# A change to a kernel

A Trainium2 kernel in Tile. Each change is traced through the code before it is run; then its result is given, and at the end why.

## The inputs

From the reference program:

~~~python
D_MODEL = 1024
BATCH = 1
SEQ = 256
DEPTH = 2
D_MIX = 2 * D_MODEL
D_SSD = D_MIX // 2
SSD_HEAD_DIM = 64
SSD_HEADS = D_SSD // SSD_HEAD_DIM
SSD_GROUPS = 2
SSD_HEADS_PER_GROUP = SSD_HEADS // SSD_GROUPS
SSD_STATE = 128
SSD_CHUNK = 128
CONV_WIDTH = 4
D_CONV = D_SSD + 2 * SSD_GROUPS * SSD_STATE
D_SGU = D_MIX - D_SSD
SGU_HEAD_DIM = 128
SGU_HEADS = D_SGU // SGU_HEAD_DIM
SGU_CHUNK = 128
D_IN_PROJ = D_SSD + D_CONV + SSD_HEADS + 2 * D_SGU
D_FF = 3584
N_EXPERTS = 8
TOP_K = 2
N_DENSE = (DEPTH + 1) // 2
N_MOE = DEPTH // 2
EPS = 1e-6
kernel_name = 'hymba_style_ssd_gmlp_moe_trunk'
_drawn_inputs = setup_inputs
def setup_inputs(seed: int = 0) -> dict:
    key = jax.random.key(seed)
    ks = jax.random.split(key, 24)
    f32 = jnp.float32
    def nrm(k, shape, scale):
        return jax.random.normal(k, shape, f32) * scale
    def gain(k, shape):
        return 1.0 + 0.02 * jax.random.normal(k, shape, f32)
    dt0 = jnp.exp(jax.random.uniform(ks[5], (DEPTH, SSD_HEADS), f32, np.log(1e-3), np.log(1e-1)))
    dt_bias = dt0 + jnp.log(-jnp.expm1(-dt0))
    a_log = jnp.log(jax.random.uniform(ks[6], (DEPTH, SSD_HEADS), f32, 1.0, 16.0))
    return {
        'x': jax.random.normal(ks[0], (BATCH, SEQ, D_MODEL), f32),
        'norm_mix_g': gain(ks[1], (DEPTH, D_MODEL)),
        'w_in': nrm(ks[2], (DEPTH, D_MODEL, D_IN_PROJ), D_MODEL ** -0.5),
        'conv_w': nrm(ks[3], (DEPTH, CONV_WIDTH, D_CONV), CONV_WIDTH ** -0.5),
        'conv_b': nrm(ks[4], (DEPTH, D_CONV), 0.02),
        'dt_bias': dt_bias,
        'a_log': a_log,
        'd_skip': gain(ks[7], (DEPTH, SSD_HEADS)),
        'ssd_norm_g': gain(ks[8], (DEPTH, D_SSD)),
        'sgu_norm_g': gain(ks[9], (DEPTH, D_SGU)),
        'sgu_norm_b': nrm(ks[10], (DEPTH, D_SGU), 0.02),
        'w_spatial': nrm(ks[11], (DEPTH, SGU_HEADS, SGU_CHUNK, SGU_CHUNK), SGU_CHUNK ** -0.5),
        'b_spatial': gain(ks[12], (DEPTH, SGU_HEADS, SGU_CHUNK)),
        'sgu_out_g': gain(ks[13], (DEPTH, D_SGU)),
        'w_out': nrm(ks[14], (DEPTH, D_MIX, D_MODEL), D_MIX ** -0.5),
        'norm_ffn_g': gain(ks[15], (DEPTH, D_MODEL)),
        'ffn_w_gate': nrm(ks[16], (N_DENSE, D_MODEL, D_FF), D_MODEL ** -0.5),
        'ffn_w_up': nrm(ks[17], (N_DENSE, D_MODEL, D_FF), D_MODEL ** -0.5),
        'ffn_w_down': nrm(ks[18], (N_DENSE, D_FF, D_MODEL), D_FF ** -0.5),
        'moe_w_router': nrm(ks[19], (N_MOE, D_MODEL, N_EXPERTS), D_MODEL ** -0.5),
        'moe_w_gate': nrm(ks[20], (N_MOE, N_EXPERTS, D_MODEL, D_FF), D_MODEL ** -0.5),
        'moe_w_up': nrm(ks[21], (N_MOE, N_EXPERTS, D_MODEL, D_FF), D_MODEL ** -0.5),
        'moe_w_down': nrm(ks[22], (N_MOE, N_EXPERTS, D_FF, D_MODEL), D_FF ** -0.5),
        'final_norm_g': gain(ks[23], (D_MODEL,)),
    }
def setup_inputs(seed=0):
    import zlib
    import numpy as np
    out = dict(_drawn_inputs(seed))
    spreads = {}
    factors = {'d_skip': 2.914, 'sgu_norm_g': 4.143, 'sgu_norm_b': 2.927, 'final_norm_g': 2.905}
    for name, (base, spread) in spreads.items():
        noise = np.random.default_rng([zlib.crc32(name.encode()), seed]).standard_normal(out[name].shape)
        drawn = base * np.exp(spread * noise) if base else spread * noise
        out[name] = __import__('jax').numpy.asarray(drawn.astype(out[name].dtype))
    for name, factor in factors.items():
        out[name] = (out[name] * factor).astype(out[name].dtype)
    return out
~~~

## The kernel

This version passes the check below.

~~~python
from contextlib import ExitStack, nullcontext
import concourse.bass as bass
import concourse.tile as tile
from concourse import mybir
from concourse._compat import with_exitstack
F32 = mybir.dt.float32
F32R = mybir.dt.float32r
BF16 = mybir.dt.bfloat16
I32 = mybir.dt.int32
AF = mybir.ActivationFunctionType
ALU = mybir.AluOpType
AX = mybir.AxisListType
PSUM = bass.MemoryType.PSUM
P = 128
T = 256
DM = 1024
DFF = 3584
NE = 8
DEPTH = 2
EPS = 1e-6
RW = 96
SILU = 3
MUL = 1
EV = 3
WARM = 48
PRIO = 400
URGENT = 1500
C_XS = 1024
C_BC = 2048
C_DT = 2560
C_U = 2576
C_V = 3600
class Trunk:
    def __init__(self, ctx, tc, a, out, taps=None):
        self.ctx, self.tc, self.nc, self.a, self.out = ctx, tc, tc.nc, a, out
        self.taps = taps or {}
        ctx_pool = lambda **k: ctx.enter_context(tc.tile_pool(**k))
        self.cp = ctx_pool(name="const", bufs=1)
        self.rp = ctx_pool(name="raw", bufs=1)
        self.wp = ctx_pool(name="split", bufs=1)
        self.ps = ctx_pool(name="psum", bufs=4, space=PSUM)
        self.slots, self.order, self.splits = [], [], []
        self.add_slots(self.rp, "raw", 2)
        self.n = 0
    def name(self, s):
        self.n += 1
        return f"{s}{self.n}"
    def tap(self, key, t):
        if key in self.taps:
            self.nc.gpsimd.dma_start(self.taps[key], t)
    def bank(self, tag="ps"):
        return self.ps.tile([P, 512], F32, tag=tag, name=self.name(tag))
    def constants(self, tp):
        nc, cp = self.nc, self.cp
        d = tp.tile([P, P], I32, name="diff")
        nc.gpsimd.iota(d, pattern=[[1, P]], base=0, channel_multiplier=-1)
        self.ident = cp.tile([P, P], F32, name="ident")
        nc.vector.tensor_scalar(self.ident, d, 0.0, None, op0=ALU.is_equal)
        self.le = cp.tile([P, P], F32, name="le")
        nc.vector.tensor_scalar(self.le, d, 0.0, None, op0=ALU.is_ge)
        self.lt = tp.tile([P, P], F32, name="lt")
        nc.vector.tensor_scalar(self.lt, d, 0.0, None, op0=ALU.is_gt)
        self.gt_r = cp.tile([P, P], F32R, name="gt")
        nc.vector.tensor_scalar(self.gt_r, d, 0.0, None, op0=ALU.is_lt)
        self.ones_r = cp.tile([P, P], F32R, name="ones")
        nc.vector.tensor_scalar(self.ones_r, d, -float(2 * P), None, op0=ALU.is_gt)
        self.gt, self.ones = self.gt_r.bitcast(F32), self.ones_r.bitcast(F32)
        s = tp.tile([P, P], I32, name="sloti")
        nc.gpsimd.iota(s, pattern=[[1, P]], base=1, channel_multiplier=0)
        self.slot = cp.tile([P, P], F32, name="slot")
        nc.vector.tensor_copy(self.slot, s)
        self.pair = cp.tile([48, 16], F32, name="pair")
        nc.vector.tensor_add(self.pair, self.ident[0:48, 0:16], self.ident[0:48, 32:48])
        self.lt_b = cp.tile([P, P], BF16, name="lt_b")
        nc.vector.tensor_copy(self.lt_b, self.lt)
        self.ones_b = cp.tile([P, P], BF16, name="ones_b")
        nc.vector.memset(self.ones_b, 1.0)
        self.eps = cp.tile([P, 1], F32, name="eps")
        nc.vector.memset(self.eps, EPS)
        self.warm(AF.Sqrt, self.eps)
        self.keep_warm(WARM)
    def params(self, tp):
        nc, cp, a = self.nc, self.cp, self.a
        rows = tp.tile([P, 2, P], F32, tag="cb", bufs=2, name="prow")
        nc.vector.memset(rows, 0.0)
        self.col = {}
        r = 0
        for key, k in (("ssd_norm_g", 8), ("sgu_out_g", 8), ("conv_b", 12), ("norm_ffn_g", 8)):
            n = 2 * k
            nc.sync.dma_start(rows[r:r + n, 0, :], a[key].rearrange("l (k p) -> (l k) p", p=P))
            self.col[key] = (0, r, k)
            r += n
        nc.sync.dma_start(rows[0:96, 1, :], a["conv_w"].rearrange("l w (k p) -> (l w k) p", p=P))
        sm = tp.tile([P, 3, 32], F32, tag="cb", bufs=2, name="smallbc")
        for i, key in enumerate(("dt_bias", "a_log", "d_skip")):
            nc.sync.dma_start(sm[:, i, :], a[key].rearrange("l h -> (l h)").partition_broadcast(P))
        return rows, sm
    def columns(self, rows, sm):
        nc, cp = self.nc, self.cp
        self.pcol = cp.tile([P, 2, P], F32, name="pcol")
        b = self.bank("acc")
        for i in range(2):
            nc.tensor.transpose(b[:, i * P:(i + 1) * P], rows[:, i, :], self.ident)
        nc.vector.tensor_copy(self.pcol, b[:, :2 * P].rearrange("p (a b) -> p a b", a=2))
        self.dtb = cp.tile([P, 32], F32, name="dtb")
        nc.vector.tensor_copy(self.dtb, sm[:, 0, :])
        self.ea = cp.tile([P, 32], F32, name="ea")
        nc.scalar.activation(self.ea, sm[:, 1, :], AF.Exp)
        self.dcol = cp.tile([P, 16], F32, name="dcol")
        dv = sm[:, 2, :].rearrange("p (x two) -> p x two", two=2)
        nc.vector.tensor_copy(self.dcol[0:64, :], dv[0:64, :, 0])
        nc.vector.tensor_copy(self.dcol[64:128, :], dv[64:128, :, 1])
    def pc(self, key, l, k):
        _, r, n = self.col[key]
        c = r + l * n + k
        return self.pcol[:, 0, c:c + 1]
    def cw(self, l, w, k):
        c = (l * 4 + w) * 12 + k
        return self.pcol[:, 1, c:c + 1]
    def bcast(self, pool, src, tag="bc", bufs=2, queue=None):
        t = pool.tile([P, DM], F32, tag=tag, bufs=bufs, name=self.name(tag))
        (queue or self.nc.gpsimd).dma_start(t, src.partition_broadcast(P))
        return t
    def next_gain(self, src, queue=None):
        self.gain = self.bcast(self.cp, src, "gain", 1, queue)
    def add_slots(self, pool, tag, n):
        self.slots += [(pool, f"{tag}{i}") for i in range(n)]
    def drop_slots(self, pool):
        self.slots = [s for s in self.slots if s[0] is not pool]
    def wload(self, view, k, c, pieces=1):
        slot = self.slots.pop(0)
        self.slots.append(slot)
        pool, tag = slot
        t = pool.tile([P, 4096], F32, tag=tag, name=self.name("raw"))
        t = t.rearrange("p (k c) -> p k c", k=k)
        for i in range(pieces):
            ks = slice(i * k // pieces, (i + 1) * k // pieces)
            self.nc.sync.dma_start(t[:, ks, :], view[:, ks, :])
        return t
    def load_cols(self, w, c0, pieces=1):
        return self.wload(w[:, c0:c0 + 512].rearrange("(k p) c -> p k c", p=P), 8, 512, pieces)
    def load_rows(self, w, r0, pieces=1):
        return self.wload(w[r0:r0 + 512, :].rearrange("(k p) c -> p k c", p=P), 4, 1024, pieces)
    def split(self, src, shape):
        nc = self.nc
        hi = self.wp.tile([P] + shape, F32R, tag="whi", bufs=4, name=self.name("whi"))
        lo = self.wp.tile([P] + shape, F32R, tag="wlo", bufs=4, name=self.name("wlo"))
        first, second = self.order.pop(0)() if self.order else (None, None)
        with self.tc.high_priority(offset=self.ahead):
            with self.behind(first):
                a = nc.scalar.copy(hi, src)
            with self.behind(second):
                b = nc.vector.tensor_sub(lo, src, hi.bitcast(F32))
        self.splits = self.splits[-3:] + [(a, b)]
        return hi, lo
    def behind(self, ins):
        return nullcontext() if ins is None else self.tc.issue_after(ins.ins)
    def subs_cols(self, raw):
        for j in range(4):
            hi, lo = self.split(raw[:, 2 * j:2 * j + 2, :], [2, 512])
            for kk in range(2):
                yield 2 * j + kk, hi[:, kk, :], lo[:, kk, :]
    def subs_rows(self, raw):
        for k in range(4):
            hi, lo = self.split(raw[:, k, :], [1024])
            yield k, hi, lo
    def mm3(self, out, sh, sl, mh, ml, start, stop, skip=False):
        mm = self.nc.tensor.matmul
        mm(out, sh, mh, start=start, stop=False, skip_group_check=skip)
        mm(out, sh, ml, start=False, stop=False, skip_group_check=skip)
        self.last_mm = mm(out, sl, mh, start=False, stop=stop, skip_group_check=skip)
        return self.last_mm
    def proj_T(self, raw, x, tag="ps"):
        xh, xl = x
        b = [self.bank(tag) for _ in range(2)]
        for k, hi, lo in self.subs_cols(raw):
            for f in range(4):
                self.mm3(b[f // 2][:, (f % 2) * T:(f % 2 + 1) * T],
                         hi[:, f * P:(f + 1) * P], lo[:, f * P:(f + 1) * P],
                         xh[:, k, :], xl[:, k, :],
                         start=(k == 0 and f % 2 == 0), stop=(k == 7), skip=True)
        return b
    def proj_tok(self, raw, x, ntok=2, tag="ps", by_token=False, between=None):
        xh, xl = x
        b = [self.bank(tag) for _ in range(ntok)]
        subs = self.subs_cols(raw)
        for group, toks in self.walk(subs, ntok, by_token):
            for t in toks:
                ts = slice(t * P, (t + 1) * P)
                if t == 1 and between is not None:
                    between()
                for k, hi, lo in group:
                    self.mm3(b[t], xh[:, k, ts], xl[:, k, ts], hi, lo, start=(k == 0), stop=(k == 7))
        return b
    @staticmethod
    def walk(subs, ntok, by_token):
        if by_token:
            yield list(subs), range(ntok)
        else:
            for s in subs:
                yield [s], range(ntok)
    def down(self, raw, x, k0, acc, first, last, ntok=2):
        xh, xl = x
        ns = [slice(n * 512, (n + 1) * 512) for n in range(2)]
        outer = [(t, range(2)) for t in range(ntok)] if last and ntok > 1 else None
        subs = self.subs_rows(raw)
        after = None
        for group in ([list(subs)] if outer else ([x] for x in subs)):
            for t, halves in outer or [(t, range(2)) for t in range(ntok)]:
                ts = slice(t * P, (t + 1) * P)
                with self.behind(after if outer else None):
                    for k, hi, lo in group:
                        for n in halves:
                            after = self.mm3(acc[t][n], xh[:, k0 + k, ts], xl[:, k0 + k, ts], hi[:, ns[n]], lo[:, ns[n]],
                                             start=(first and k == 0), stop=(last and k == 3))
    def split_psum(self, hi, lo, b):
        return self.nc.scalar.copy(hi, b), self.nc.vector.tensor_sub(lo, b, hi.bitcast(F32))
    def warm(self, func, after):
        j = self.cp.tile([P, 1], F32, tag="junk", name=self.name("junk"))
        self.nc.scalar.activation(j, after, func, scale=0.0, bias=self.ones[:, 0:1])
    def keep_warm(self, n):
        b = self.bank()
        for _ in range(n):
            self.nc.tensor.matmul(b[:, :P], self.ones_b, self.lt_b, start=True, stop=True)
    def rstd(self, pool, ss, n, name):
        r = pool.tile([P, 1], F32, tag="rstd", bufs=8, name=self.name(name))
        self.sqrt = self.nc.scalar.activation(r, ss, AF.Sqrt, bias=self.eps, scale=1.0 / n)
        self.nc.vector.reciprocal(r, r)
        return r
    def rstd_vec(self, pool, ss, n, name):
        nc = self.nc
        w = ss.shape[-1]
        t = [pool.tile([P, w], F32, tag=f"nw{i}", bufs=2, name=self.name(name)) for i in range(3)]
        x, y, z = t
        nc.vector.tensor_scalar(x, ss, 1.0 / n, EPS, op0=ALU.mult, op1=ALU.add)
        yi = y.bitcast(I32)
        nc.vector.tensor_scalar(yi, x.bitcast(I32), 1, None, op0=ALU.logical_shift_right)
        nc.vector.tensor_scalar(yi, yi, -1.0, float(0x5f3759df), op0=ALU.mult, op1=ALU.add)
        for _ in range(3):
            nc.vector.tensor_mul(z, y, y)
            nc.vector.scalar_tensor_tensor(z, z, -0.5, x, op0=ALU.mult, op1=ALU.mult)
            nc.vector.scalar_tensor_tensor(y, z, 1.5, y, op0=ALU.add, op1=ALU.mult)
        return y
    def rms_scale(self, pool, c, scratch):
        ss = pool.tile([P, 1], F32, tag="ss", bufs=4, name=self.name("ss"))
        self.nc.scalar.activation(scratch, self.h[:, c, :], AF.Square, accum_out=ss)
        return self.rstd(pool, ss, DM, "rn")
    def norm_T(self, pool, g, xh, xl, hn):
        sqrt, scale, (hi, lo) = self._norm_T(pool, g, xh, xl, hn, 0)
        added = []
        def add():
            added.append(self.rest(self.splits[-1][1]))
            return sqrt, lo
        self.order = [lambda: (sqrt, scale), add] + [lambda: (hi, added[0])] * 2
        return lambda: self._norm_T(pool, g, xh, xl, hn, 1, hi)
    def _norm_T(self, pool, g, xh, xl, hn, c, after=None):
        nc = self.nc
        with self.tc.high_priority(offset=URGENT):
            with self.behind(after):
                r = self.rms_scale(pool, c, hn[:, c, :])
            sqrt = self.sqrt
            scale = nc.vector.scalar_tensor_tensor(hn[:, c, :], self.h[:, c, :], r, g, op0=ALU.mult, op1=ALU.mult)
            for q in range(2):
                b = self.bank()
                for k in range(4):
                    kk = 4 * q + k
                    nc.tensor.transpose(b[:, k * P:(k + 1) * P], hn[:, c, kk * P:(kk + 1) * P], self.ident)
                bv = b.rearrange("p (k t) -> p k t", k=4)
                d = slice(4 * q, 4 * q + 4), slice(c * P, (c + 1) * P)
                last = self.split_psum(xh[:, d[0], d[1]], xl[:, d[0], d[1]], bv)
        return sqrt, scale, last
    def conv(self, mp, l, b, f0, dst):
        nc = self.nc
        acc = mp.tile([P, 2, T], F32, tag="cacc", bufs=2, name=self.name("cacc"))
        for i in range(2):
            k = f0 + i
            src = b[:, i * T:(i + 1) * T]
            nc.scalar.activation(acc[:, i, :], src, AF.Identity, scale=self.cw(l, 3, k), bias=self.pc("conv_b", l, k))
            for s in range(1, 4):
                nc.vector.scalar_tensor_tensor(acc[:, i, s:], src[:, :T - s], self.cw(l, 3 - s, k),
                                               acc[:, i, s:], op0=ALU.mult, op1=ALU.add)
        nc.scalar.activation(dst, acc, AF.Silu)
    def router(self, l, i):
        nc = self.nc
        self.wr = self.cp.tile([P, 7 * NE + RW], F32, name="wr")
        nc.vector.memset(self.wr[:, 8 * NE:], 0.0)
        wr = self.wr[:, 0:8 * NE].rearrange("p (k e) -> p k e", k=8)
        nc.gpsimd.dma_start(wr, self.a["moe_w_router"][i].rearrange("(k p) e -> p k e", p=P))
        _, r0, n = self.col["norm_ffn_g"]
        g = self.pcol[:, 0, r0 + l * n:r0 + l * n + n, None]
        nc.vector.tensor_tensor(wr, wr, g.to_broadcast([P, 8, NE]), op=ALU.mult)
    def softplus_dt(self, mp, l, b):
        nc = self.nc
        tl = lambda s: mp.tile([P, 2, 16], F32, tag=s, name=self.name(s))
        hb = lambda t: t[:, None, l * 16:(l + 1) * 16].to_broadcast([P, 2, 16])
        x, ab, u, den, s, s2, q, dt, da = (tl("dt" + str(i)) for i in range(9))
        nc.vector.tensor_add(x, b, hb(self.dtb))
        nc.vector.scalar_tensor_tensor(ab, x, -1.0, x, op0=ALU.mult, op1=ALU.max)
        nc.scalar.activation(u, ab, AF.Exp, scale=-1.0)
        nc.vector.tensor_scalar(den, u, 2.0, None, op0=ALU.add)
        nc.vector.reciprocal(den, den)
        nc.vector.tensor_mul(s, u, den)
        nc.vector.tensor_mul(s2, s, s)
        nc.vector.tensor_scalar(q, s2, 1.0 / 15.0, None, op0=ALU.mult)
        for k in (13, 11, 9, 7, 5, 3):
            nc.vector.scalar_tensor_tensor(q, q, 1.0 / k, s2, op0=ALU.add, op1=ALU.mult)
        nc.vector.scalar_tensor_tensor(q, q, 1.0, s, op0=ALU.add, op1=ALU.mult)
        nc.vector.tensor_scalar(dt, x, 0.0, None, op0=ALU.max)
        nc.vector.scalar_tensor_tensor(dt, q, 2.0, dt, op0=ALU.mult, op1=ALU.add)
        nc.vector.scalar_tensor_tensor(da, dt, -1.0, hb(self.ea), op0=ALU.mult, op1=ALU.mult)
        return dt, da
    def sum_sq(self, mp, y, c, ss_bank, col):
        nc = self.nc
        ys = y[:, :, c * P:(c + 1) * P]
        sq = mp.tile([P, 8, P], F32, tag="sq", bufs=1, name=self.name("sq"))
        nc.scalar.activation(sq, ys, AF.Square)
        red = mp.tile([P, P], F32, tag="red", bufs=2, name=self.name("red"))
        nc.vector.tensor_reduce(red, sq.rearrange("p k t -> p t k"), axis=AX.X, op=ALU.add)
        nc.tensor.matmul(ss_bank[:, col:col + 1], red, self.ones[:, 0:1], start=True, stop=True)
    def split_y(self, y, yh, yl, key, l):
        nc = self.nc
        for k in range(8):
            g = self.pc(key, l, k)
            nc.scalar.activation(yh[:, k, :], y[:, k, :], AF.Identity, scale=g)
            nc.vector.scalar_tensor_tensor(yl[:, k, :], y[:, k, :], g, yh[:, k, :].bitcast(F32),
                                           op0=ALU.mult, op1=ALU.subtract)
    def mixer(self, l, mp, sp):
        nc, a = self.nc, self.a
        w_in, w_out = a["w_in"][l], a["w_out"][l]
        big = lambda s, tag=None, bufs=1, dt=F32: mp.tile([P, 8, T], dt, tag=tag or s, bufs=bufs, name=self.name(s))
        xh, xl = (self.mx.tile([P, 8, T], F32R, tag=s, name=self.name(s)) for s in ("xh", "xl"))
        hn = mp.tile([P, 2, DM], F32, tag="u", name=self.name("hn"))
        raws = [self.load_cols(w_in, C_V, 4)]
        rows = self.params(sp) if l == 0 else None
        raws.append(self.load_cols(w_in, C_V + 512))
        dma = (nc.sync if l == 0 else nc.gpsimd).dma_start
        wd = sp.tile([P, 8, 16], F32, tag="wd", name=self.name("wd"))
        ws = sp.tile([P, 8, P], F32, tag="xde", name=self.name("ws"))
        bsp = sp.tile([P, 8, P], F32, tag="bsp", name=self.name("bsp"))
        vg, vb = (sp.tile([P, DM], F32, tag="bc", bufs=2, name=self.name("bc")) for _ in range(2))
        dma(ws, a["w_spatial"][l].rearrange("h i j -> i h j"))
        dma(wd, w_in[:, C_DT:C_DT + 16].rearrange("(k p) c -> p k c", p=P))
        dma(vg, a["sgu_norm_g"][l].partition_broadcast(P))
        dma(vb, a["sgu_norm_b"][l].partition_broadcast(P))
        dma(bsp, a["b_spatial"][l].partition_broadcast(P))
        if l:
            second = self.norm_T(sp, self.gain, xh, xl, hn)
        else:
            second = None
            for c in range(2):
                _, _, (hi, lo) = self._norm_T(sp, self.gain, xh, xl, hn, c)
                if c == 0:
                    self.order = [lambda after=(hi, lo): after]
        x = (xh, xl)
        v = sp.tile([P, 2, DM], F32, tag="hv", name=self.name("v"))
        def v_half(j):
            self.ahead = PRIO if l or j else 0
            b = self.proj_tok(raws[j], x, by_token=(l > 0 and j == 0), between=None if j else second)
            for t in range(2):
                nc.scalar.activation(v[:, t, 512 * j:512 * j + 512], b[t], AF.Gelu)
        v_half(0)
        self.next_gain(a["norm_ffn_g"][l])
        if rows is not None:
            self.columns(*rows)
        nc.gpsimd.affine_select(ws, ws, pattern=[[0, 8], [-1, P]], compare_op=ALU.is_ge, fill=0.0,
                                base=0, channel_multiplier=1)
        wsT = sp.tile([P, 8, P], F32, tag="wsT", name=self.name("wsT"))
        for q in range(2):
            b = self.bank("acc")
            with self.behind(self.last_mm):
                for i in range(4):
                    nc.tensor.transpose(b[:, i * P:(i + 1) * P], ws[:, 4 * q + i, :], self.ident)
            nc.vector.tensor_copy(wsT[:, 4 * q:4 * q + 4, :], b.rearrange("p (h i) -> p h i", h=4))
        v_half(1)
        mv = sp.tile([P, 2, 2], F32, tag="mv", name=self.name("mv"))
        for t in range(2):
            st = sp.tile([P, 2, 6], F32, tag="bst", bufs=2, name=self.name("bst"))
            for j in range(2):
                nc.vector.bn_stats(st[:, j, :], v[:, t, 512 * j:512 * j + 512])
            nc.vector.bn_aggr(mv[:, t, :], st)
        shift = sp.tile([P, 2], F32, tag="dt0", name=self.name("shift"))
        nc.vector.tensor_scalar(shift, mv[:, :, 0], -1.0, None, op0=ALU.mult)
        for t in range(2):
            nc.scalar.activation(v[:, t, :], v[:, t, :], AF.Identity, bias=shift[:, t:t + 1])
        r = self.rstd_vec(sp, mv[:, :, 1], 1.0, "rv")
        for t in range(2):
            nc.vector.scalar_tensor_tensor(v[:, t, :], v[:, t, :], r[:, t:t + 1], vg, op0=ALU.mult, op1=ALU.mult)
            nc.vector.tensor_add(v[:, t, :], v[:, t, :], vb)
        u = big("u")
        for c in range(2):
            cs = slice(c * P, (c + 1) * P)
            for q in range(2):
                b = self.bank("acc")
                for i in range(4):
                    hd = 4 * q + i
                    nc.tensor.matmul(b[:, i * P:(i + 1) * P], v[:, c, hd * P:(hd + 1) * P], wsT[:, hd, :], start=True, stop=True)
                nc.vector.tensor_add(u[:, 4 * q:4 * q + 4, cs], b.rearrange("p (h i) -> p h i", h=4), bsp[:, 4 * q:4 * q + 4, :])
        bcT = sp.tile([P, 4, T], F32, tag="bcT", name=self.name("bcT"))
        b = self.proj_T(self.load_cols(w_in, C_BC), x)
        for i in range(2):
            self.conv(sp, l, b[i], 8 + 2 * i, bcT[:, 2 * i:2 * i + 2, :])
        if l % 2:
            self.router(l, l // 2)
        xs = big("xs")
        xdt = sp.tile([P, 2, DM], F32, tag="xdt", name=self.name("xdt"))
        for j in range(2):
            b = self.proj_T(self.load_cols(w_in, C_XS + 512 * j), x)
            for i in range(2):
                f0 = 4 * j + 2 * i
                self.conv(sp, l, b[i], f0, xs[:, f0:f0 + 2, :])
        wdt = mp.tile([P, 8, P], F32R, tag="yh", name=self.name("wdt"))
        nc.gpsimd.memset(wdt.bitcast(F32), 0.0)
        self.split_psum(wdt[:, :, 0:16], wdt[:, :, 32:48], wd)
        b = self.bank("acc")
        for k in range(8):
            for n in range(2):
                nc.tensor.matmul(b[:, :T], wdt[:, k, :], x[n][:, k, :], start=(k + n == 0), stop=(k + n == 8))
        dtT = sp.tile([48, T], F32, tag="btok", name=self.name("dtT"))
        nc.vector.tensor_copy(dtT, b[0:48, :T])
        b = self.bank("acc")
        for t in range(2):
            nc.tensor.matmul(b[:, 16 * t:16 * t + 16], dtT[:, t * P:(t + 1) * P], self.pair, start=True, stop=True)
        dt, da = self.softplus_dt(sp, l, b[:, :32].rearrange("p (c h) -> p c h", c=2))
        sc = lambda s: sp.tile([P, 16, P], F32, tag="sc", bufs=2, name=self.name(s))
        dec = []
        dah = sp.tile([P, 2, 16], F32R, tag="dt1", name=self.name("dah"))
        dal = sp.tile([P, 2, 16], F32, tag="dt3", name=self.name("dal"))
        nc.scalar.copy(dah, da)
        nc.vector.tensor_sub(dal, da, dah.bitcast(F32))
        def seg(b, w, e, q):
            for n in range(2):
                m = e[q // 2][:, n, 4 * (q % 2):4 * (q % 2) + 4, :].rearrange("p h t -> p (h t)")
                nc.tensor.matmul(b, w, m, start=(n == 0), stop=(n == 1))
        btok = sp.tile([P, 2 * P], F32, tag="btok", name=self.name("btok"))
        cexp = None
        for c in range(2):
            cs = slice(c * P, (c + 1) * P)
            e = []
            for g in range(2):
                both = mp.tile([P, 2, 8, P], F32R, tag=("yh", "yl")[g], name=self.name("e"))
                nc.vector.tensor_tensor(both[:, 0], self.le[:, None, :].to_broadcast([P, 8, P]),
                                        dah.bitcast(F32)[:, c, 8 * g:8 * g + 8, None].to_broadcast([P, 8, P]), op=ALU.mult)
                for i in range(8):
                    nc.scalar.activation(both[:, 1, i, :], self.le, AF.Copy, scale=dal[:, c, 8 * g + i:8 * g + i + 1])
                e.append(both)
            d = sc("d")
            for q in range(4):
                b = self.bank("acc")
                seg(b, self.gt_r, e, q)
                nc.scalar.activation(d[:, 4 * q:4 * q + 4, :], b.rearrange("p (h t) -> p h t", h=4), AF.Exp)
            cb = sp.tile([P, 2, P], F32, tag="cb", bufs=2, name=self.name("cb"))
            b = self.bank("acc")
            for gr in range(2):
                nc.tensor.matmul(b[:, gr * P:(gr + 1) * P], bcT[:, gr, cs], bcT[:, 2 + gr, cs], start=True, stop=True)
            for gr in range(2):
                nc.vector.tensor_mul(cb[:, gr, :], b[:, gr * P:(gr + 1) * P], self.le)
                nc.vector.tensor_mul(d[:, 8 * gr:8 * gr + 8, :], d[:, 8 * gr:8 * gr + 8, :],
                                     cb[:, gr:gr + 1, :].to_broadcast([P, 8, P]))
            dec.append(d)
            if c == 1:
                cexp = sc("cexp")
                for q in range(4):
                    b = self.bank("acc")
                    seg(b, self.ones_r, e, q)
                    nc.scalar.activation(cexp[:, 4 * q:4 * q + 4, :], b.rearrange("p (h t) -> p h t", h=4), AF.Exp)
                for gr in range(2):
                    nc.vector.tensor_mul(cexp[:, 8 * gr:8 * gr + 8, :], cexp[:, 8 * gr:8 * gr + 8, :],
                                         bcT[:, 2 + gr:3 + gr, cs].to_broadcast([P, 8, P]))
            for q in range(2):
                b = self.bank("acc")
                for i in range(4):
                    nc.tensor.transpose(b[:, i * P:(i + 1) * P], xs[:, 4 * q + i, cs], self.ident)
                nc.vector.tensor_tensor(xdt[:, c, 512 * q:512 * q + 512].rearrange("p (h e) -> p h e", h=8),
                                        b.rearrange("p (h e) -> p h e", h=8),
                                        dt[:, c, 8 * q:8 * q + 8, None].to_broadcast([P, 8, 64]), op=ALU.mult)
            if c == 0:
                b = self.bank("acc")
                nc.tensor.matmul(b[:, :16], self.gt, da[:, 0, :], start=True, stop=True)
                dte = sp.tile([P, 16], F32, tag="dte", name=self.name("dte"))
                nc.scalar.activation(dte, b[:, :16], AF.Exp)
                b = self.bank("acc")
                for gr in range(2):
                    nc.tensor.transpose(b[:, gr * P:(gr + 1) * P], bcT[:, gr, cs], self.ident)
                nc.scalar.copy(btok, b[:, :2 * P])
                xde = sp.tile([P, DM], F32, tag="xde", name=self.name("xde"))
                nc.vector.tensor_tensor(xde.rearrange("p (h e) -> p h e", h=16),
                                        xdt[:, 0, :].rearrange("p (h e) -> p h e", h=16),
                                        dte[:, :, None].to_broadcast([P, 16, 64]), op=ALU.mult)
                prev = sp.tile([P, DM], F32, tag="prev", name=self.name("prev"))
                for gr in range(2):
                    b = self.bank("acc")
                    nc.tensor.matmul(b, btok[:, gr * P:(gr + 1) * P], xde[:, 512 * gr:512 * gr + 512], start=True, stop=True)
                    nc.scalar.copy(prev[:, 512 * gr:512 * gr + 512], b)
            for q in range(2):
                b = self.bank("acc")
                for i in range(4):
                    for j in range(2):
                        hd = 2 * (4 * q + i) + j
                        o = b[64 * j:64 * j + 64, i * P:(i + 1) * P]
                        hs = slice(hd * 64, hd * 64 + 64)
                        nc.tensor.matmul(o, xdt[:, c, hs], d[:, hd, :], start=True, stop=(c == 0))
                        if c == 1:
                            nc.tensor.matmul(o, prev[:, hs], cexp[:, hd, :], start=False, stop=True)
                for i in range(4):
                    f = 4 * q + i
                    nc.vector.scalar_tensor_tensor(xs[:, f, cs], xs[:, f, cs], self.dcol[:, l * 8 + f:l * 8 + f + 1],
                                                   b[:, i * P:(i + 1) * P], op0=ALU.mult, op1=ALU.add)
        return x, xs, u
    def mixer_out(self, l, mp, xpool, x, xs, u):
        nc, a = self.nc, self.a
        w_in, w_out = a["w_in"][l], a["w_out"][l]
        big = lambda s, tag=None, bufs=1, dt=F32: mp.tile([P, 8, T], dt, tag=tag or s, bufs=bufs, name=self.name(s))
        for j in range(2):
            b = self.proj_T(self.load_cols(w_in, C_U + 512 * j), x)
            for i in range(2):
                f0 = 4 * j + 2 * i
                ug = self.mb.tile([P, 2, T], F32, tag="zu", bufs=2, name=self.name("ug"))
                nc.scalar.activation(ug, b[i].rearrange("p (f t) -> p f t", f=2), AF.Gelu)
                nc.vector.tensor_mul(u[:, f0:f0 + 2, :], u[:, f0:f0 + 2, :], ug)
        gh, gl = big("gh", "yh", dt=F32R), big("gl", "yl", dt=F32R)
        self.split_y(u, gh, gl, "sgu_out_g", l)
        for j in range(2):
            b = self.proj_T(self.load_cols(w_in, 512 * j), x)
            for i in range(2):
                f0 = 4 * j + 2 * i
                z = self.mb.tile([P, 2, T], F32, tag="zu", bufs=2, name=self.name("z"))
                nc.scalar.activation(z, b[i].rearrange("p (f t) -> p f t", f=2), AF.Silu)
                nc.vector.tensor_mul(xs[:, f0:f0 + 2, :], xs[:, f0:f0 + 2, :], z)
        self.add_slots(xpool, "rawx", 4)
        self.slots = self.slots[2:] + self.slots[:2]
        acc = [[self.bank("acc") for _ in range(2)] for _ in range(2)]
        for j in range(2):
            self.down(self.load_rows(w_out, DM + 512 * j), (gh, gl), 4 * j, acc, j == 0, j == 1)
        ssb = self.bank()
        for c in range(2):
            self.sum_sq(self.mb, u, c, ssb, c)
        r = self.rstd_vec(self.mb, ssb[:, 0:2], DM, "rg")
        yh, yl = (self.mx.tile([P, 8, T], F32R, tag=s, name=self.name(s)) for s in ("xh", "xl"))
        self.split_y(xs, yh, yl, "ssd_norm_g", l)
        self.add_h(acc, r)(None)
        ssb = self.bank("acc")
        for c in range(2):
            self.sum_sq(self.mb, xs, c, ssb, c)
        r = self.rstd_vec(self.cp, ssb[:, 0:2], DM, "rs")
        acc = [[self.bank() for _ in range(2)] for _ in range(2)]
        self.warm(AF.Sqrt, r[:, 0:1])
        for j in range(2):
            self.down(self.load_rows(w_out, 512 * j), (yh, yl), 4 * j, acc, j == 0, j == 1)
        self.rest = self.add_h(acc, r)
    def add_h(self, acc, r=None):
        self._add_h(acc, r, 0)
        return lambda after: self._add_h(acc, r, 1, after)
    def _add_h(self, acc, r, t, after=None):
        nc = self.nc
        with self.tc.high_priority(offset=URGENT), self.behind(after):
            for n in range(2):
                hs = self.h[:, t, n * 512:(n + 1) * 512]
                if r is None:
                    ins = nc.vector.tensor_add(hs, acc[t][n], hs)
                else:
                    ins = nc.vector.scalar_tensor_tensor(hs, acc[t][n], r[:, t:t + 1], hs, op0=ALU.mult, op1=ALU.add)
        return ins
    def ffn(self, l, i, fp):
        nc, a = self.nc, self.a
        wg, wu, wd = a["ffn_w_gate"][i], a["ffn_w_up"][i], a["ffn_w_down"][i]
        xh = fp.tile([P, 8, T], F32R, name=self.name("fxh"))
        xl = fp.tile([P, 8, T], F32R, name=self.name("fxl"))
        hn = fp.tile([P, 2, DM], F32, name=self.name("fhn"))
        second = self.norm_T(fp, self.gain, xh, xl, hn)
        x = (xh, xl)
        acc = [[self.bank("acc") for _ in range(2)] for _ in range(2)]
        nch = DFF // 512
        pend = None
        def turn(hh, hl, sg):
            for q in range(2):
                b = self.bank()
                for k in range(4):
                    nc.tensor.transpose(b[:, k * P:(k + 1) * P], sg[:, q, k * P:(k + 1) * P], self.ident)
                ts = slice(q * P, (q + 1) * P)
                self.split_psum(hh[:, :, ts], hl[:, :, ts], b.rearrange("p (k t) -> p k t", k=4))
        for c in range(nch + 1):
            cur = None
            if c < nch:
                hh = fp.tile([P, 4, T], F32R, tag="hh", bufs=2, name=self.name("hh"))
                hl = fp.tile([P, 4, T], F32R, tag="hl", bufs=2, name=self.name("hl"))
                sg = fp.tile([P, 2, 512], F32, tag="sg", bufs=2, name=self.name("sg"))
                proj = (lambda raw, between=None: self.proj_tok(raw, x, by_token=True, between=between)) if c == 0 else (
                    lambda raw, between: self.proj_T(raw, x))
                bg = proj(self.load_cols(wg, 512 * c), second)
                if c == 1:
                    turn(*pend, sg0)
                if c == 0:
                    self.next_gain(a["norm_mix_g"][l + 1])
                for q in range(2):
                    nc.scalar.activation(sg[:, q, :], bg[q], AF.Silu)
                bu = proj(self.load_cols(wu, 512 * c), None)
                for q in range(2):
                    nc.vector.tensor_mul(sg[:, q, :], bu[q], sg[:, q, :])
                    if c == 0:
                        sg0 = sg
                    else:
                        s = slice(2 * q, 2 * q + 2)
                        self.split_psum(hh[:, s, :], hl[:, s, :], sg[:, q, :].rearrange("p (f t) -> p f t", f=2))
                if c == nch - 1:
                    self.warm(AF.Sqrt, hh[:, 3, T - 1:T].bitcast(F32))
                cur = (hh, hl)
            if pend is not None:
                self.down(self.load_rows(wd, 512 * (c - 1)), pend, 0, acc, c == 1, c == nch)
            pend = cur
        self.rest = self.add_h(acc)
    def moe(self, l, i, ep):
        nc, a = self.nc, self.a
        hn = ep.tile([P, 2, DM], F32, name="mhn")
        xt = [ep.tile([P, 8, P], F32, tag=s, name="mxt") for s in ("exh", "exl")]
        tl = lambda s, dt=F32: ep.tile([P, 2, NE], dt, name=s)
        gates, mask, pos = tl("gates"), tl("mask", BF16), tl("pos")
        with self.tc.high_priority(offset=URGENT):
            finish = self.route(ep, hn, xt, self.wr, gates, mask)
            b = self.bank()
            nc.tensor.matmul(b[:, 0:NE], self.lt_b, mask[:, 0, :], start=True, stop=True)
            nc.tensor.matmul(b[:, NE:2 * NE], self.ones_b, mask[:, 0, :], start=True, stop=False)
            nc.tensor.matmul(b[:, NE:2 * NE], self.lt_b, mask[:, 1, :], start=False, stop=True)
            nc.vector.scalar_tensor_tensor(pos, b[:, :2 * NE].rearrange("p (c e) -> p c e", c=2), 1.0, mask,
                                           op0=ALU.add, op1=ALU.mult)
            first = self.gather(ep, hn, pos[:, :, 0:1])
            finish()
        self.order = [lambda: (None, None)] * 2 + [lambda: (self.sqrt, self.chosen)] * 2
        self.tap("gates", gates)
        self.tap("pos", pos)
        b = self.bank()
        for t in range(2):
            nc.tensor.matmul(b[:, 0:NE], self.ones_b, mask[:, t, :], start=(t == 0), stop=(t == 1))
        cmax = ep.tile([P, 1], F32, name="cmax")
        nc.vector.tensor_reduce(cmax, b[:, 0:NE], axis=AX.X, op=ALU.max)
        cint = ep.tile([P, 1], I32, name="cint")
        nc.vector.tensor_copy(cint, cmax)
        pos2 = tl("pos2")
        nc.vector.tensor_scalar(pos2, pos, -float(P), None, op0=ALU.add)
        most = nc.values_load(cint[0:1, 0:1], min_val=0, max_val=T)
        w = a["moe_w_gate"][i], a["moe_w_up"][i], a["moe_w_down"][i]
        self.experts(ep, hn, pos, gates, *w, range(NE), first)
        self.finish(ep)
        with self.tc.If(most > P):
            self.experts(ep, hn, pos2, gates, *w, range(NE))
            self.finish(ep)
    def finish(self, ep):
        nc = self.nc
        o = [ep.tile([P, DM], F32, tag=s, name=self.name("o")) for s in ("exl", "ey")]
        ss = ep.tile([P, 2, 2], F32, tag="ssf", name=self.name("ssf"))
        halves = [slice(512 * n, 512 * n + 512) for n in range(2)]
        for n in range(2):
            for c in range(2):
                nc.scalar.activation(o[c][:, halves[n]], self.h[:, c, halves[n]], AF.Square, accum_out=ss[:, c, n:n + 1])
        for c in range(2):
            nc.vector.tensor_add(ss[:, c, 0:1], ss[:, c, 0:1], ss[:, c, 1:2])
            r = self.rstd(ep, ss[:, c, 0:1], DM, "rn")
            for n in range(2):
                nc.vector.scalar_tensor_tensor(o[c][:, halves[n]], self.h[:, c, halves[n]], r, self.gain[:, halves[n]],
                                               op0=ALU.mult, op1=ALU.mult)
                nc.sync.dma_start(self.out[0, c * P:(c + 1) * P, halves[n]], o[c][:, halves[n]])
    def route(self, ep, hn, xt, wr, gates, mask):
        nc = self.nc
        lg = ep.tile([P, 2, NE], F32, name="lg")
        lower = ep.tile([P, NE, NE], F32, tag="esg", name="lower")
        e = self.slot[:, :NE]
        nc.vector.tensor_tensor(lower, e[:, None, :].to_broadcast([P, NE, NE]),
                                e[:, :, None].to_broadcast([P, NE, NE]), op=ALU.is_lt)
        for c in range(2):
            for q in range(2):
                b = self.bank()
                for k in range(4):
                    kk = 4 * q + k
                    nc.tensor.transpose(b[:, k * P:(k + 1) * P], self.h[:, c, kk * P:(kk + 1) * P], self.ident)
                (nc.vector.tensor_copy if q else nc.scalar.copy)(xt[c][:, 4 * q:4 * q + 4, :], b.rearrange("p (k t) -> p k t", k=4))
            if c == 0:
                self.rest(None)
        rs = []
        for c in range(2):
            with self.behind(self.sqrt if c else None):
                rs.append(self.rms_scale(ep, c, hn[:, c, :]))
        self.warm(AF.Exp, rs[1])
        sqrt = self.sqrt
        for c in range(2):
            b = self.bank()
            for k in range(8):
                mm = nc.tensor.matmul(b[:, 0:RW], xt[c][:, k, :], wr[:, NE * k:NE * k + RW], start=(k == 0), stop=(k == 7))
            nc.vector.tensor_scalar(lg[:, c, :], b[:, 0:NE], rs[c], None, op0=ALU.mult)
            scale = nc.vector.scalar_tensor_tensor(hn[:, c, :], self.h[:, c, :], rs[c], self.gain, op0=ALU.mult, op1=ALU.mult)
        with self.behind(mm):
            self.keep_warm(36)
        tl = lambda s: ep.tile([P, 2, NE], F32, name=self.name(s))
        col = lambda s: ep.tile([P, 2], F32, name=self.name(s))
        wide = lambda t: t[:, :, None].to_broadcast([P, 2, NE])
        pairs = [P, 2, NE, NE]
        tt = nc.vector.tensor_tensor
        both = ep.tile([P, 2, P], F32, tag="sel", name="pairs")
        gt, eq = (both[:, n, :].rearrange("p (t i j) -> p t i j", t=2, i=NE) for n in range(2))
        theirs, own = lg[:, :, None, :].to_broadcast(pairs), lg[:, :, :, None].to_broadcast(pairs)
        place = tl("place")
        tt(eq, theirs, own, op=ALU.is_equal)
        tt(gt, theirs, own, op=ALU.is_gt)
        tt(eq, eq, lower[:, None, :, :].to_broadcast(pairs), op=ALU.mult)
        tt(gt, gt, eq, op=ALU.add)
        nc.vector.tensor_reduce(place, gt, axis=AX.X, op=ALU.add)
        nc.vector.tensor_scalar(mask, place, 1.5, None, op0=ALU.is_lt)
        def finish():
            pick, top = [tl("pick") for _ in range(2)], [col("top") for _ in range(2)]
            for n in range(2):
                nc.vector.tensor_scalar(pick[n], place, float(n), None, op0=ALU.is_equal)
                at = tl("at")
                tt(at, pick[n], lg, op=ALU.mult)
                nc.vector.tensor_reduce(top[n], at, axis=AX.X, op=ALU.add)
            e2, w1, w2 = col("e2"), col("w1"), col("w2")
            nc.vector.tensor_sub(e2, top[1], top[0])
            nc.scalar.activation(e2, e2, AF.Exp)
            nc.vector.tensor_scalar(w1, e2, 1.0, None, op0=ALU.add)
            nc.vector.reciprocal(w1, w1)
            nc.vector.tensor_mul(w2, e2, w1)
            for n, w in ((0, w1), (1, w2)):
                tt(pick[n], pick[n], wide(w), op=ALU.mult)
            nc.vector.tensor_add(gates, pick[0], pick[1])
        return finish
    def gather(self, ep, hn, pos):
        nc = self.nc
        sel = ep.tile([P, 2, P], F32, tag="sel", name=self.name("sel"))
        self.chosen = nc.vector.tensor_tensor(sel, self.slot[:, None, :].to_broadcast([P, 2, P]),
                                              pos.to_broadcast([P, 2, P]), op=ALU.is_equal)
        xh = ep.tile([P, 8, P], F32R, tag="exh", name=self.name("exh"))
        xl = ep.tile([P, 8, P], F32R, tag="exl", name=self.name("exl"))
        for q in range(2):
            b = self.bank()
            for k in range(4):
                kk = 4 * q + k
                for t in range(2):
                    nc.tensor.matmul(b[:, k * P:(k + 1) * P], hn[:, t, kk * P:(kk + 1) * P], sel[:, t, :],
                                     start=(t == 0), stop=(t == 1))
            s = slice(4 * q, 4 * q + 4)
            self.split_psum(xh[:, s, :], xl[:, s, :], b.rearrange("p (k t) -> p k t", k=4))
        selT = ep.tile([P, 2, P], F32R, tag="selT", bufs=2, name=self.name("selT"))
        b = self.bank()
        for t in range(2):
            nc.tensor.transpose(b[:, t * P:(t + 1) * P], sel[:, t, :], self.ident)
        nc.scalar.copy(selT, b[:, :2 * P].rearrange("p (c t) -> p c t", c=2))
        return (xh, xl), selT
    def scatter(self, ep, acc, selT, gate, final):
        nc = self.nc
        halves = [slice(512 * n, 512 * n + 512) for n in range(2)]
        y = [None, None]
        def take(n):
            y[n] = ep.tile([P, 2, 512], F32R, tag="exh" if final and n else "ey", name=self.name("ey"))
            self.split_psum(y[n][:, 0, :], y[n][:, 1, :], acc[0][n])
        def give(n):
            for t in range(2):
                b = self.bank()
                nc.tensor.matmul(b, selT[:, t, :], y[n][:, 0, :], start=True, stop=False)
                nc.tensor.matmul(b, selT[:, t, :], y[n][:, 1, :], start=False, stop=True)
                hs = self.h[:, t, halves[n]]
                nc.vector.scalar_tensor_tensor(hs, b, gate[:, t, :], hs, op0=ALU.mult, op1=ALU.add)
        take(0)
        if final:
            take(1)
        yield
        give(0)
        if not final:
            take(1)
            yield
        give(1)
    def experts(self, ep, hn, pos, gates, wg, wu, wd, which, first=None):
        nc = self.nc
        nch = DFF // 512
        e0, end = which[0], which[-1] + 1
        ready = {e0: first or self.gather(ep, hn, pos[:, :, e0:e0 + 1])}
        pend, tail = None, None
        def turned(sg, late=True):
            b = self.bank()
            with self.behind(self.last_mm if late else None):
                for k in range(4):
                    nc.tensor.transpose(b[:, k * P:(k + 1) * P], sg[:, k * P:(k + 1) * P], self.ident)
            return b
        def halved(b, after=(None, None)):
            hh = ep.tile([P, 4, P], F32R, tag="ehh", name=self.name("ehh"))
            hl = ep.tile([P, 4, P], F32R, tag="ehl", name=self.name("ehl"))
            with self.tc.high_priority(offset=URGENT), self.behind(after[0]), self.behind(after[1]):
                self.split_psum(hh, hl, b.rearrange("p (k t) -> p k t", k=4))
            return hh, hl
        for e, c in [(e, c) for e in which for c in range(nch)] + [(end, 0)]:
            cur = None
            if e < end:
                x, selT = ready[e]
                near_end = e == end - 1 and c == nch - 1
                pieces = 4 if e == end - 1 and c >= nch - 3 else 1
                bg = self.proj_tok(self.load_cols(wg[e], 512 * c, pieces), x, 1)[0]
                if pend is not None:
                    pend = pend[:2] + (turned(pend[2]), pend[3])
                sg = ep.tile([P, 512], F32, tag="esg", name=self.name("esg"))
                bu = self.proj_tok(self.load_cols(wu[e], 512 * c, pieces), x, 1)[0]
                if pend is not None:
                    pend = pend[:2] + (halved(pend[2], self.splits[EV]), pend[3])
                with self.tc.high_priority(offset=URGENT), self.behind(self.splits[SILU][0]):
                    nc.scalar.activation(sg, bg, AF.Silu)
                if c == nch - 1 and e + 1 < end:
                    ready[e + 1] = self.gather(ep, hn, pos[:, :, e + 1:e + 2])
                if near_end:
                    with self.tc.high_priority(offset=URGENT):
                        nc.vector.tensor_mul(sg, bu, sg)
                    early = halved(turned(sg, False))
                    self.warm(AF.Sqrt, early[0][:, 3, P - 1:P].bitcast(F32))
            if tail is not None:
                next(tail, None)
            if pend is not None:
                pe, pch, hT, pselT = pend
                if pch == 0:
                    acc = [[self.bank("acc") for _ in range(2)]]
                self.down(self.load_rows(wd[pe], 512 * pch, pieces), hT, 0, acc, pch == 0, pch == nch - 1, 1)
                if e == end and first is not None:
                    self.next_gain(self.a["final_norm_g"], nc.sync)
                if pch == nch - 1:
                    tail = self.scatter(ep, acc, pselT, gates[:, :, pe:pe + 1], e == end)
                    next(tail)
            if e < end:
                if not near_end:
                    with self.tc.high_priority(offset=URGENT), self.behind(None if pend is None else self.splits[MUL][1]):
                        nc.vector.tensor_mul(sg, bu, sg)
                cur = (e, c, early if near_end else sg, selT)
            pend = cur
        next(tail, None)
    def run(self):
        nc, tc, a = self.nc, self.tc, self.a
        self.rest = lambda after: None
        self.h = self.cp.tile([P, 2, DM], F32, name="h")
        nc.sync.dma_start(self.h[:, 0, :], a["x"][0, 0:P, :])
        self.gain = self.cp.tile([P, DM], F32, tag="gain", name="gain")
        nc.sync.dma_start(self.gain, a["norm_mix_g"][0].partition_broadcast(P))
        nc.sync.dma_start(self.h[:, 1, :], a["x"][0, P:2 * P, :])
        with tc.tile_pool(name="setup", bufs=1, side="right") as tp:
            self.constants(tp)
        for l in range(DEPTH):
            last = l == DEPTH - 1
            pool = lambda s: tc.tile_pool(name=f"{s}{l}", bufs=1, reuse_waits="tile")
            with pool("mixa") as mp, pool("mixb") as self.mb, pool("mixx") as self.mx:
                with tc.tile_pool(name=f"ssd{l}", bufs=1, side="right", reuse_waits="tile") as sp:
                    st = self.mixer(l, mp, sp)
                xp = tc.tile_pool(name=f"raw{l}", bufs=1, side="right", reuse_waits="tile")
                xpool = xp.__enter__()
                self.mixer_out(l, mp, xpool, *st)
            self.tap(f"mix{l}", self.h)
            if l % 2 == 0:
                with pool("ffn") as fp:
                    self.ffn(l, l // 2, fp)
                self.tap(f"ffn{l}", self.h)
            else:
                with pool("rawe") as rp, pool("moe") as ep:
                    self.add_slots(rp, "rawe", 2)
                    self.moe(l, l // 2, ep)
                    self.drop_slots(rp)
            self.drop_slots(xpool)
            xp.__exit__(None, None, None)
@with_exitstack
def trunk_kernel(ctx: ExitStack, tc: tile.TileContext, ins, out, taps=None):
    Trunk(ctx, tc, ins, out, taps).run()
_INS = ['x', 'norm_mix_g', 'w_in', 'conv_w', 'conv_b', 'dt_bias', 'a_log', 'd_skip', 'ssd_norm_g',
        'sgu_norm_g', 'sgu_norm_b', 'w_spatial', 'b_spatial', 'sgu_out_g', 'w_out', 'norm_ffn_g',
        'ffn_w_gate', 'ffn_w_up', 'ffn_w_down', 'moe_w_router', 'moe_w_gate', 'moe_w_up',
        'moe_w_down', 'final_norm_g']
def kernel(**inputs):
    import numpy as np
    import concourse.bacc as bacc
    from concourse.bass_utils import run_bass_kernel_spmd
    nc = bacc.Bacc("TRN2", target_bir_lowering=False, num_devices=1)
    arrays, ins = {}, {}
    for name in _INS:
        arr = np.ascontiguousarray(inputs[name])
        arrays[f"in_{name}_dram"] = arr
        ins[name] = nc.dram_tensor(f"in_{name}_dram", arr.shape, mybir.dt.from_np(arr.dtype), kind="ExternalInput").ap()
    out = nc.dram_tensor("out_0_dram", (1, T, DM), F32, kind="ExternalOutput").ap()
    with tile.TileContext(nc) as tc:
        trunk_kernel(tc, ins, out)
    r = run_bass_kernel_spmd(nc, [arrays], core_ids=[0])
    return r.results[0]["out_0_dram"]
~~~

## The check

Each version is built for the chip and then run in the instruction-level simulator with its race detector on. The run must end, and the outputs must be finite and agree with the reference within bounds. A version can fail by a data race, a semaphore race, a deadlock, NaN or inf, wrong values, a read of memory that it has not written, or a refusal by the build. The simulator fills memory that was never written with NaN and refuses most reads of bytes that still belong to an earlier tile. Tile gives a tile its slot at its first write; tiles of one tag take their slots in the order in which the code first writes them, while other ready work may be reordered; a deadlock over slots is found when the kernel is built.

## Change 1, to the kernel above

~~~diff
--- before.py
+++ after.py
@@ -22,6 +22,7 @@
 SILU = 3
 MUL = 1
 EV = 3
+WAIT = 3
 WARM = 48
 PRIO = 400
 URGENT = 1500
@@ -781,7 +782,7 @@
             hh = ep.tile([P, 4, P], F32R, tag="ehh", name=self.name("ehh"))
             hl = ep.tile([P, 4, P], F32R, tag="ehl", name=self.name("ehl"))
             with self.tc.high_priority(offset=URGENT), self.behind(after[0]), self.behind(after[1]):
-                self.split_psum(hh, hl, b.rearrange("p (k t) -> p k t", k=4))
+                self.halved = self.split_psum(hh, hl, b.rearrange("p (k t) -> p k t", k=4))
             return hh, hl
         for e, c in [(e, c) for e in which for c in range(nch)] + [(end, 0)]:
             cur = None
@@ -804,7 +805,7 @@
                     with self.tc.high_priority(offset=URGENT):
                         nc.vector.tensor_mul(sg, bu, sg)
                     early = halved(turned(sg, False))
-                    self.warm(AF.Sqrt, early[0][:, 3, P - 1:P].bitcast(F32))
+                    self.order = [lambda: (None, None)] * WAIT + [lambda: self.halved]
             if tail is not None:
                 next(tail, None)
             if pend is not None:
@@ -812,6 +813,9 @@
                 if pch == 0:
                     acc = [[self.bank("acc") for _ in range(2)]]
                 self.down(self.load_rows(wd[pe], 512 * pch, pieces), hT, 0, acc, pch == 0, pch == nch - 1, 1)
+                if e == end:
+                    with self.behind(self.splits[-1][0]):
+                        self.warm(AF.Sqrt, self.eps)
                 if e == end and first is not None:
                     self.next_gain(self.a["final_norm_g"], nc.sync)
                 if pch == nch - 1:
~~~

### Trace

1. Hunks in order.
   - `WAIT = 3` is a new constant.
   - `self.halved = self.split_psum(hh, hl, ...)` keeps the ACT copy and DVE subtract that write tags `ehh` and `ehl`.
   - The near-end `warm` on `early[0]` goes. `self.order = [lambda: (None, None)] * WAIT + [lambda: self.halved]` replaces it, steering the next four `split` calls (tags `whi`, `wlo`).
   - After `down`, when `e == end`, `warm(AF.Sqrt, self.eps)` is issued behind `self.splits[-1][0]` (tag `junk`).

2. Names. Is `self.halved` set before it is read? `split_psum` returns `(copy, sub)`, both instructions, so `first.ins` in `behind` exists. The closure `halved` is a local name and the attribute does not shadow it. In trip (7,6), `halved` runs twice: once for `pend[2]`, then for `early`. The lambda is called later, so it yields early's pair. Engines match: `first` is ACT and steers `nc.scalar.copy(hi, src)`; `second` is DVE and steers `tensor_sub`.

3. Which splits pop the list? `moe` sets four entries before `experts`, and the first `load_cols` projection consumes all four in `subs_cols`. Every later trip finds the list empty. In trip (7,6) both projections finish their splits before the near-end block. `gather` is skipped because `e + 1 < end` is 8 < 8. `next(tail, None)` uses only `split_psum`. So the next `split` calls belong to `down` with `pend = (7, 5, hT, selT)`: `subs_rows` makes k = 0, 1, 2, 3. The first three get `(None, None)`; k = 3 gets early's copy and subtract.

4. Slots. How many does `ehh` have? The pool is `pool("moe")` with `bufs=1`, and `ep.tile([P, 4, P], F32R, tag="ehh", ...)` names no `bufs`. One slot each for `ehh` and `ehl`.

5. Middle trip, say (3,2): `halved(pend[2], ...)` writes the one `ehh` tile, and `down` in that trip reads it through `hT`. The next `halved` comes a trip later in the code, after those reads. One slot suffices.

6. Trip (7,6): `pend[:2] + (halved(...), ...)` writes tile A (chunk 5). Then `early = halved(turned(sg, False))` asks for tile B (chunk 6) in the same slot. A's reads come later in the code: `self.down(..., hT, 0, acc, ...)`, whose `mm3` reads `xh[:, k0 + k, ts]` for k = 0..3. B's copy therefore must wait until A is released, that is, until the k = 3 matmuls finish. In the old version does that close a cycle? Nothing in chunk 5's `down` depended on B; only the removed `warm` and the final `down` did, so the scheduler could put B's copy after those matmuls.

7. With the change, the k = 3 split is traced inside `issue_after(early copy)`. The edge makes `hi` of k = 3 come after B's copy on ACT, and `lo` come after B's subtract on DVE. Following it:
   - B's copy needs the `ehh` slot, so it needs A released.
   - A's release needs the k = 3 `mm3` of chunk 5.
   - That `mm3` reads `hi` and `lo` of the k = 3 split.
   - That split must follow B's copy.

   This is a closed cycle. Could `high_priority` break it? Priority picks among ready instructions, and neither end becomes ready. Could A be released before k = 3? No: releases wait for all accessors of the tile, and the k = 3 slice is one of them.

8. The value of WAIT matters: three free entries put the edge on the fourth of chunk 5's four splits, the last reader's producer. An edge falling in the final `down` (chunk 6) would follow B anyway. The count here is exact, so the edge lands inside chunk 5.

9. Remaining places. The new `warm` reads `self.eps`, written by memset in `constants`, and `self.ones`; it writes `junk`, whose earlier users finish alone. Its edge points at the last split's ACT copy, already traced. The table function is still Sqrt, so values would not change. No fault here.

10. Weighing: the cycle over the single `ehh`/`ehl` slot does not depend on schedule or data, and the code is traced for both `experts` calls. It is met while the schedule is built, ahead of any run. The forecast is a deadlock found at build.

Verdict before the run: it deadlocks (chance of passing: 4 in 100).

### Result

The version deadlocked.

~~~text
DeadlockException: Deadlock detected!
Tile ehh2763_14346 (needed by I-14348, InstTensorCopy from kernel.py::218) is waiting for a slot of tag 'ehh' of pool 'moe1' (bufs=1); all of that tag's slots are held by ehh2760_14335.
If the tiles on a line above must be live at the same time, raise bufs= for their tag or give some of them another tag.
  line 880, in kernel: with tile.TileContext(nc) as tc:
~~~

## Trying a fix

Step 7 found this cycle: the message's `ehh2763_14346` is its tile B, awaited by I-14348, and `ehh2760_14335` is tile A, holding the only slot. `early` needs other storage; `exh` and `exl`, idle once expert 7's projections end, supply it without extra space.

~~~diff
--- before.py
+++ after.py
@@ -779,7 +779,7 @@
                     nc.tensor.transpose(b[:, k * P:(k + 1) * P], sg[:, k * P:(k + 1) * P], self.ident)
             return b
-        def halved(b, after=(None, None)):
-            hh = ep.tile([P, 4, P], F32R, tag="ehh", name=self.name("ehh"))
-            hl = ep.tile([P, 4, P], F32R, tag="ehl", name=self.name("ehl"))
+        def halved(b, after=(None, None), tags=("ehh", "ehl")):
+            hh = ep.tile([P, 4, P], F32R, tag=tags[0], name=self.name(tags[0]))
+            hl = ep.tile([P, 4, P], F32R, tag=tags[1], name=self.name(tags[1]))
             with self.tc.high_priority(offset=URGENT), self.behind(after[0]), self.behind(after[1]):
                 self.halved = self.split_psum(hh, hl, b.rearrange("p (k t) -> p k t", k=4))
@@ -805,5 +805,5 @@
                     with self.tc.high_priority(offset=URGENT):
                         nc.vector.tensor_mul(sg, bu, sg)
-                    early = halved(turned(sg, False))
+                    early = halved(turned(sg, False), tags=("exh", "exl"))
                     self.order = [lambda: (None, None)] * WAIT + [lambda: self.halved]
             if tail is not None:
~~~

B's copy now waits for the release of expert 7's `x`, whose last readers are the `bu` matmuls that `sg` already needs, so the edge on k = 3 closes no cycle. Both tags already hold 1024 floats per partition and B needs 512, so space is unchanged. The new risk is the next user of each tag: `y[1]` and `finish`'s first output. Both follow the final `down` anyway, so a pass is likely. Chance of passing: 90 in 100.

The patched version passed the check.

The pass confirms that the cycle over the single slot is gone with `WAIT = 3` and the whole change kept; the patched version was not run on a chip. The patch cures the fault for the check and gives up no part of the change. Two slots for `ehh` and `ehl` would remove the same cycle, if the space is there; that was not built. The moved `warm` was not tested alone.

## Why change 1 failed

The rule is Tile's slot release: a tile gives up its slot only after all its accessors, and an ordering edge may not make one of those accessors wait for the next tile of the same slot. The build's report shows the slot held; it does not print the added edge, which comes from `self.order`. Before the change no entry there tied chunk 5's splits to `early`, so its copy could wait out those matmuls.

On a chip. The build stops while the instructions are being ordered, so no program exists and nothing reaches a chip.

The trace in hindsight. The forecast was right, by the right cause. Step 7 decided it, on the counts of steps 3, 4 and 6: four splits, three free, one slot. Step 8 is false in "would follow B anyway": the splits of chunk 6 read only raw weights, so without the edge they need not follow B; only their matmuls read it. Such an edge would be harmless because B does not wait for those splits. The failing build settles that priority does not break the cycle, and the patched version shows that the edge on k = 3 is sound once B has storage that chunk 5 does not hold. No step rested on left-out lines.

To carry over. When an added ordering edge queues an instruction behind the write of a new tile, check whether the old tile whose slot the new one takes still has an accessor that needs that instruction, directly or through others, and count exactly which split a list such as `self.order` gives the edge to.
